# A change to a kernel

A Trainium2 kernel in raw Bass. Each change is traced through the code before it is run; then its result is given, and at the end why.

## The inputs

From the reference program:

~~~python
D_MODEL = 1024
BATCH = 1
SEQ = 1024
DEPTH = 1
HEAD_DIM = 64
N_HEADS = D_MODEL // HEAD_DIM
N_HEADS_SB = N_HEADS // 2
N_HEADS_DIL = N_HEADS - N_HEADS_SB
D_SB = N_HEADS_SB * HEAD_DIM
D_DIL = N_HEADS_DIL * HEAD_DIM
D_IN = 3 * D_SB + 3 * D_DIL
D_FF = 2816
DILATED_PATTERNS = ((128, 1), (512, 4), (2048, 16))
BLOCK = 128
ROPE_THETA = 10000.0
RMS_EPS = 1e-6
HALF_STEP = 0.5
kernel_name = 'hybrid_stickbreak_dilated_macaron'
_drawn_inputs = setup_inputs
def setup_inputs(seed: int = 0) -> dict:
    key = jax.random.key(seed)
    ks = jax.random.split(key, 16)
    def normal(k, shape, scale):
        return jax.random.normal(k, shape, jnp.float32) * scale
    def gain(k, shape):
        return 1.0 + 0.02 * jax.random.normal(k, shape, jnp.float32)
    dm, df = D_MODEL ** -0.5, D_FF ** -0.5
    return {
        'x': normal(ks[0], (BATCH, SEQ, D_MODEL), 1.0),
        'ffn1_norm': gain(ks[1], (DEPTH, D_MODEL)),
        'ffn1_w_gate': normal(ks[2], (DEPTH, D_MODEL, D_FF), dm),
        'ffn1_w_up': normal(ks[3], (DEPTH, D_MODEL, D_FF), dm),
        'ffn1_w_down': normal(ks[4], (DEPTH, D_FF, D_MODEL), df),
        'mix_norm': gain(ks[5], (DEPTH, D_MODEL)),
        'w_in': normal(ks[6], (DEPTH, D_MODEL, D_IN), dm),
        'sb_out_norm': gain(ks[7], (DEPTH, D_SB)),
        'dil_out_norm': gain(ks[8], (DEPTH, D_DIL)),
        'w_out': normal(ks[9], (DEPTH, D_MODEL, D_MODEL), dm),
        'ffn2_norm': gain(ks[10], (DEPTH, D_MODEL)),
        'ffn2_w_gate': normal(ks[11], (DEPTH, D_MODEL, D_FF), dm),
        'ffn2_w_up': normal(ks[12], (DEPTH, D_MODEL, D_FF), dm),
        'ffn2_w_down': normal(ks[13], (DEPTH, D_FF, D_MODEL), df),
        'final_norm': gain(ks[14], (D_MODEL,)),
    }
def setup_inputs(seed=0):
    import zlib
    import numpy as np
    out = dict(_drawn_inputs(seed))
    spreads = {}
    factors = {'ffn1_norm': 5.052,
     'sb_out_norm': 5.703,
     'dil_out_norm': 5.956,
     'ffn2_norm': 8.0,
     'final_norm': 2.873}
    for name, (base, spread) in spreads.items():
        noise = np.random.default_rng([zlib.crc32(name.encode()), seed]).standard_normal(out[name].shape)
        drawn = base * np.exp(spread * noise) if base else spread * noise
        out[name] = jnp.asarray(drawn.astype(out[name].dtype))
    for name, factor in factors.items():
        out[name] = (out[name] * factor).astype(out[name].dtype)
    return out
~~~

## The kernel

This version passes the check below. Parts that the changes do not touch are left out, as marked.

~~~python
from contextlib import ExitStack
import numpy as np
import concourse.bass as bass
from concourse import mybir
F32 = mybir.dt.float32
F32R = mybir.dt.float32r
ALU = mybir.AluOpType
ACT = mybir.ActivationFunctionType
P = 128
SEQ = 1024
D = 1024
DFF = 2816
HEAD = 64
HALF = 512
TT = SEQ // P
KT = D // P
CH = 2
PAIRS = 4
GROUP = D // 2
EPS = 1e-6
SCALE = HEAD ** -0.5
NEG = -1e30
class Norm:
    def __init__(self, sem, tag, b, gain, xn_hi, xn_lo):
        self.b, self.gain, self.xn_hi, self.xn_lo = b, gain, xn_hi, xn_lo
        self.square_root = sem(f"{tag}_sum_of_squares_and_root")
        self.rstd = sem(f"{tag}_rstd")
# ... lines 28 to 54 left out
        b, half, f = self.b, r // 2, 4 * (r % 2)
# ... lines 56 to 65 left out
        half, f = r // 2, 4 * (r % 2)
# ... lines 67 to 71 left out
        half, f = r // 2, 4 * (r % 2)
# ... lines 73 to 81 left out
NP = DFF // (2 * P)
# ... lines 83 to 86 left out
RING = 8
# ... lines 88 to 93 left out
DOWN = ((H11, "w00", 0, True, (0, 0)), (H21, "w10", 4, True, (0, 0)), (HS2, T2_AT, 0, False, (0, 1)),
# ... lines 95 to 99 left out
def ffn_block(nc, b, sem, tag, weights, norm, next_norm, t, scratch, x_src, store, load_x=False, next_weights=None,
              final_gain=None):
# ... lines 102 to 105 left out
        raw = (b.w_raw, t.up_raw)
# ... lines 107 to 142 left out
        w_sum, w_hi_done, w_split = sem(f"{tag}_w_sum"), sem(f"{tag}_w_hi_done"), sem(f"{tag}_w_split")
# ... lines 144 to 150 left out
        y_added = sem(f"{tag}_y_added")
        stored = sem(f"{tag}_stored")
# ... lines 153 to 156 left out
        block = ctx.enter_context(nc.Block())
# ... lines 158 to 629 left out
STEPS = 8
SB_KIND, DIL_KIND = 0, 1
HALVES = 6
Q, K, V = 0, 1, 2
PRODUCTS = ((Q, 0), (K, 0), (Q, 1), (K, 1), (V, 0), (V, 1))
ROTATED = 4
ROTATE_BEHIND = 1
UNITS = ((3, 2), (3, 2), (3, 3, 2), (3, 3, 2), (3, 3, 2, 0), (3, 3, 2, 0), (2, 2, 1, 0, 0), (0, 0, 1, 0, 0))
ENDS = {next(s for s in range(STEPS) if sum(map(sum, UNITS[:s + 1])) >= KT * (j + 1)): j for j in range(HALVES)}
# ... lines 639 to 644 left out
def bank_count(s):
    return sum(banks_of(u) for u in range(s))
BANKS = bank_count(STEPS)
# ... lines 648 to 665 left out
def v_turned_in(it, kind, s, project):
    if s == 0:
        return it, kind, 1
    if s == STEPS - 1 and project:
        return it + (kind + 1) // 2, (kind + 1) % 2, 0
    return None
# ... lines 672 to 697 stand in the diff
        w_loaded = [sem(f"w_loaded{i}") for i in range(2)]
        w_hi_done, w_split = sem("w_hi_done"), sem("w_split")
        proj_ready, proj_free = sem("proj_ready"), sem("proj_free")
        sb_hi_done, sb_split = sem("sb_qk_hi_done"), sem("sb_qk_split")
        rot_swapped = [sem(f"rot_swapped{i}") for i in range(2)]
        rot_cos, rot_sin, rot_sum = (sem(f"rot_{n}") for n in ("cos", "sin", "sum"))
        rot_hi_done, rot_split = sem("rot_hi_done"), sem("rot_split")
        z_ready = sem("z_ready")
        gates_ready, products_ready, sb_weights = sem("gates_ready"), sem("products_ready"), sem("sb_weights")
        dil_max, dil_negmax, dil_exp, dil_inv, dil_weights = (
# ... lines 708 to 718 stand in the diff
        values = b.ps[:, BANK_PV, :].rearrange("p (a n c) -> p a n c", a=2, n=2)
        def n_keys(s):
# ... lines 721 to 727 left out
        def pair_of(it, kind, ahead):
            k = kind + ahead
# ... lines 730 to 735 stand in the diff
                n = 3 * kind + piece
                slot = n % 2
                first = address(sp, (6 * it + n) * P)
# ... lines 739 to 747 stand in the diff
                    for part in range(2):
                        src = head * HEAD + part * 32
                        dst = head * HEAD + (1 - part) * 32
                        sp.dma_start(rot_swap[j % 2][dst:dst + 32, :], qk_raw[j % 2][src:src + 32, :]
                                     ).then_inc(rot_swapped[j % 2], 16)
            def store_part(it, kind, part):
                cols = slice(part * HALF, (part + 1) * HALF)
                sp.wait_ge(o_copied, 1 + STEPS * run(it, kind) + 4 * part + 4)
                for head in range(2):
                    first = address(sp, kind * GROUP + it * P + head * HEAD)
                    sp.dma_start(o_dram[bass.ds(first, HEAD), cols], o_stage[:, head, cols]
                                 ).then_inc(o_stored[part], 16)
            def one_run(it, kind, project=True, more=True):
                it1, kind1 = pair_of(it, kind, 1)
                it2, kind2 = pair_of(it, kind, 2)
                if project:
                    load_weights(it1, kind1, V)
                if kind1 == DIL_KIND:
                    swap_halves(it1, kind1, 0)
                    swap_halves(it1, kind1, 1)
                if more:
                    load_weights(it2, kind2, Q)
# ... lines 770 to 787 stand in the diff
            sp.sem_inc(w_loaded[1], 16)
            load_weights(0, 0, V)
            sp.wait_ge(b.x_stored, 16 * TT)
# ... lines 791 to 795 left out
            sp.sem_inc(o_stored[0], 32)
            sp.sem_inc(o_stored[1], 32)
            with sp.Fori(0, PAIRS - 1) as it:
# ... lines 799 to 807 stand in the diff
                for a in range(2):
                    nk = n_keys(s)
                    beta = weight[s % 2][a][:, SEQ - nk:SEQ]
                    pool.wait_ge(products_ready, 2 * STEPS * it + 2 * s + a + 1)
                    pool.tensor_tensor(beta, beta, stay[s % 2][a][:, SEQ - nk + 1:SEQ + 1], ALU.mult
                                       ).then_inc(sb_weights, 1)
            def split_weights(it, kind, piece):
                n = 3 * kind + piece
                slot = n % 2
# ... lines 817 to 819 left out
            def rotate_cos(it, j):
# ... lines 821 to 824 left out
                pool.tensor_tensor(rot_out[:, :], qk_raw[j % 2][:, :], cos_sb[:, half * HALF:(half + 1) * HALF],
                                   ALU.mult).then_inc(rot_cos, 1)
            def projected_lo(it, j):
                piece, half = PRODUCTS[j]
                cols = slice(half * HALF, (half + 1) * HALF)
# ... lines 830 to 866 stand in the diff
                if j == 2:
# ... lines 868 to 872 left out
            with pool.Fori(0, PAIRS - 1) as it:
# ... lines 874 to 880 stand in the diff
                n = 3 * kind + piece
                slot = n % 2
                act.wait_ge(w_loaded[slot], 16 * (3 * it + n // 2 + 1))
# ... lines 884 to 922 left out
            def projected(it, kind, j, bank=BANK_PROJ):
                piece, half = PRODUCTS[j]
                cols = slice(half * HALF, (half + 1) * HALF)
# ... lines 926 to 928 left out
                else:
                    if kind == DIL_KIND:
                        act.wait_ge(rot_split, 1 + ROTATED * it + j - (j > 0))
                    if kind == SB_KIND and (j > 1 or not (isinstance(it, int) and it == 0)):
                        act.wait_ge(sb_split, ROTATED * it + j - (j > 0))
                    act.activation(qk_raw[j % 2][:, :], b.ps[:, bank, :], ACT.Copy).then_inc(proj_free, 1)
                if piece != V and kind == SB_KIND:
                    act.wait_ge(proj_free, 1 + HALVES * run(it, kind) + j + 1)
                    act.activation(qk_hi[kind][piece][:, cols], qk_raw[j % 2][:, :], ACT.Copy).then_inc(sb_hi_done, 1)
# ... lines 938 to 946 stand in the diff
                act.activation(qk_hi[DIL_KIND][piece][:, half * HALF:(half + 1) * HALF], rot_out[:, :],
                               ACT.Copy).then_inc(rot_hi_done, 1)
            def values_low(it, kind, s):
                act.wait_ge(pv_ready, 4 + BANKS * run(it, kind) + bank_count(s + 1))
                act.activation(o_low[:, :, :], values[HEAD:P, :, 0, :], ACT.Copy
                               ).then_inc(o_low_done, 1)
            def step(it, kind, s, project=True, last=False):
                it1, kind1 = pair_of(it, kind, 1)
                nit, nkind, ns = (it, kind, s + 1) if s < STEPS - 1 else (it1, kind1, 0)
                ahead = not (last and s == STEPS - 1)
                leads = nkind == SB_KIND
                if ahead and leads:
                    elementwise(nit, nkind, ns, 0)
                if v_turned_in(it, kind, s, project):
                    i = turn_index(s, -1, True)
                    v_hi_part(*v_turned_in(it, kind, s, project), 1 + TURNS * run(it, kind) + i, BANK_TURN + i % 2)
                for j in range(banks_of(s)):
                    if project and ends_before(s, j):
                        projected(it1, kind1, ENDS[s])
                    weights_hi(it, kind, s, j, project)
                    if values_done(it, kind, s, j):
                        values_low(*values_done(it, kind, s, j))
                    if ahead and not leads and j == 0:
# ... lines 970 to 975 stand in the diff
                    projected(it1, kind1, ENDS[s])
                if project and s == 0:
                    split_weights(it1, kind1, K)
                if project and ENDS.get(s) == 2:
# ... lines 980 to 989 stand in the diff
            norm.hi_part(act, 2, 0)
            for j in range(HALVES):
# ... lines 992 to 1010 left out
        def _(dve):
# ... lines 1012 to 1086 left out
            def step(it, kind, s, project=True, last=False):
                it1, kind1 = pair_of(it, kind, 1)
                nit, nkind, ns = (it, kind, s + 1) if s < STEPS - 1 else (it1, kind1, 0)
                ahead = not (last and s == STEPS - 1)
                rot = None
                if project and kind1 == DIL_KIND and ENDS.get(s - 1, HALVES) < ROTATED:
                    rot = (it1, ENDS[s - 1])
                leads = nkind == DIL_KIND
                if ahead and leads:
                    elementwise(nit, nkind, ns, 0)
                if v_turned_in(it, kind, s, project):
                    i = turn_index(s, -1, True)
                    v_lo_part(*v_turned_in(it, kind, s, project), 1 + TURNS * run(it, kind) + i, BANK_TURN + i % 2)
                for j in range(banks_of(s)):
                    weights_lo(it, kind, s, j, project)
                    if values_done(it, kind, s, j):
                        values_out(*values_done(it, kind, s, j))
                    if ahead and not leads and j == 0:
                        elementwise(nit, nkind, ns, 0)
                    if ahead and j == (0 if leads else min(1, banks_of(s) - 1)):
# ... lines 1107 to 1119 stand in the diff
            norm.lo_part(dve, 2, 0)
            for j in range(HALVES):
                if j == 0:
# ... lines 1123 to 1128 stand in the diff
                for a in range(2):
                    ones = dve.memset(stay[s][a][:, SEQ:SEQ + 1], 1.0)
            ones.then_inc(tables_ready, 1)
# ... lines 1132 to 1141 left out
        def _(pe):
# ... lines 1143 to 1220 left out
            def values_behind(it, kind, s, j, n):
                bank = banks_back(it, kind, s, j, n)
                if bank:
                    it0, kind0, s0, _ = bank
                    weighted_values(*bank, not (isinstance(it0, int) and it0 == PAIRS - 1 and kind0 == DIL_KIND))
            def step(it, kind, s, proj=True, last=False):
                it1, kind1 = pair_of(it, kind, 1)
                nit, nkind, ns = (it, kind, s + 1) if s < STEPS - 1 else (it1, kind1, 0)
                if not (last and s == STEPS - 1):
                    scores(nit, nkind, ns)
                if v_turned_in(it, kind, s, proj):
                    i = turn_index(s, -1, True)
                    turn_v(*v_turned_in(it, kind, s, proj), BANK_TURN + i % 2, 1 + TURNS * run(it, kind) + i - 1)
# ... lines 1234 to 1246 stand in the diff
            pe.sem_inc(proj_free, 1)
            pe.sem_inc(proj_ready, 1)
            pe.sem_inc(pv_ready, 4)
            pe.sem_inc(o_copied, 1)
            pe.sem_inc(rot_split, 1)
# ... lines 1252 to 1270 left out
def stage_free(it, kind, s):
    v_turn = not (isinstance(it, int) and it == PAIRS - 1 and kind == DIL_KIND)
    if s < 2:
        n = turn_index(s + STEPS - 2, banks_of(s + STEPS - 2) - 1, True) + 1 - TURNS
    else:
        n = turn_index(s - 2, banks_of(s - 2) - 1, v_turn) + 1
# ... lines 1277 to 1436 stand in the diff
    def __init__(self, sb, work=None):
        self.work = sb("work", [P, TT * D]) if work is None else work
        self.xr_hi, self.xr_lo = (sb(f"x_operands_{n}", [P, 3, 4, HALF], F32R) for n in ("hi", "lo"))
        self.wr_hi, self.wr_lo = (sb(f"w_ring_{n}", [P, 4, HALF], F32R) for n in ("hi", "lo"))
# ... lines 1441 to 1443 left out
def constants():
    half = HEAD // 2
    inv_freq = np.float32(10000.0) ** (-np.arange(half, dtype=np.float32) / np.float32(half))
    ang = (np.arange(SEQ, dtype=np.float32)[None, :] * inv_freq[:, None]).astype(np.float32).astype(np.float64)
    cos, sin = np.cos(ang).astype(np.float32), np.sin(ang).astype(np.float32)
# ... lines 1449 to 1453 left out
    mask = np.stack([neg[row], neg[row + HEAD], ident[row], ident[row + HEAD]], axis=1)
# ... lines 1455 to 1458 left out
    log_count = np.where(count > 0, np.log(np.maximum(count, 1.0)) / SCALE, NEG).astype(np.float32)
    return {"ident_c": ident, "mask_c": mask, "log_count_c": log_count, "cos_c": cos_rows, "sin_c": sin_rows}
def build(nc, a, out):
    x_dram = nc.dram_tensor("x_between", [SEQ, D], F32, kind="Internal").ap()
    o_dram = nc.dram_tensor("o_between", [D, SEQ], F32, kind="Internal").ap()
    with ExitStack() as ctx:
        def sem(name):
            return ctx.enter_context(nc.semaphore(name))
        def sb(name, shape, dt=F32):
            return ctx.enter_context(nc.sbuf_tensor(name, shape, dt))
        b = Buffers()
        b.ps = ctx.enter_context(nc.psum_tensor("banks", [P, 8, HALF], F32))
        b.ident = sb("ident_sb", [P, P])
        gains = sb("gains_sb", [P, 4, KT])
        b.eps, b.sumsq, b.root, b.rstd = sb("eps", [P, 1]), sb("sumsq", [P, TT]), sb("root", [P, TT]), sb("rstd", [P, TT])
        b.scaled = sb("scaled_rows", [P, 4, D])
        b.w_raw = sb("w_raw", [P, CH, KT, P])
        b.w_hi = [sb(f"w_hi{t}", [P, KT, P], F32R) for t in range(CH)]
        b.w_lo = [sb(f"w_lo{t}", [P, KT, P], F32R) for t in range(CH)]
        b.first_pair = [sb(f"first_{n}", [P, KT, SEQ], F32R) for n in ("hi", "lo")]
# ... lines 1479 to 1482 left out
        mix_norm = Norm(sem, "mix_norm", b, gains[:, 1, :], *b.first_pair)
        ffn2_norm = Norm(sem, "ffn2_norm", b, gains[:, 3, :], None, None)
        final_norm = Norm(sem, "final_norm", b, None, None, None)
        scratch = (nc.dram_tensor("h_operands", [NP, P, 7, HALF], F32, kind="Internal").ap(),
                   nc.dram_tensor("down_operands", [NP, P, 2, 2, HALF], F32, kind="Internal").ap())
        with ExitStack() as first:
# ... lines 1489 to 1504 stand in the diff
    import concourse.bacc as bacc
    from concourse.bass_utils import run_bass_kernel_spmd as run
# ... lines 1507 to 1515 left out
        "mix_norm": feature_tiles(i["mix_norm"]),
# ... lines 1517 to 1533 left out
~~~

## The check

Each version is built for the chip and then run in the instruction-level simulator with its race detector on. The run must end, and the outputs must be finite and agree with the reference within bounds. A version can fail by a data race, a semaphore race, a deadlock, NaN or inf, wrong values, a read of memory that it has not written, or a refusal by the build. The simulator fills memory that was never written with NaN and refuses most reads of bytes that still belong to an earlier tile.

## Change 1, to the kernel above

~~~diff
--- before.py
+++ after.py
@@ -672,26 +672,51 @@
 def units_between(s, j):
     start = sum(map(sum, UNITS[:s])) + sum(UNITS[s][:j])
     return start, start + UNITS[s][j]
-def heads_block(nc, b, sem, norm, w_in, mask, log_count, cos, sin, o_dram, w_out, group_gain):
+OUT_TILES = 4
+OUT_SUMS = ((0, 1, 2), (3, 4), (5, 6), (7,))
+SUMS_IN_SLOT = {9: 0, 18: 1}
+SUMS_BEHIND = {15: 2, 19: 3}
+FIRST_SLOT = 10
+IN_SLOTS = BANKS - FIRST_SLOT
+TILE_IN_SLOT = {3: 0, 4: 1, 6: 2, 8: 3, 14: 4, 18: 5}
+PRODUCTS_OUT = 4 * TT
+def slot_of(s, j):
+    return bank_count(s) + j
+def heads_block(nc, outer, b, sem, norm, w_in, mask, log_count, cos, sin, o_dram, w_out, group_gain, x_dram):
     with ExitStack() as ctx:
         def sb(name, shape, dt=F32):
             return ctx.enter_context(nc.sbuf_tensor(f"heads_{name}", shape, dt))
-        cos_sb, sin_sb = sb("cos", [P, SEQ]), sb("sin", [P, SEQ])
+        with ExitStack() as early:
+            def until_last_run(name, shape, dt=F32):
+                return early.enter_context(nc.sbuf_tensor(f"heads_{name}", shape, dt))
+            stay = [[until_last_run(f"stay{s}{a}", [P, SEQ + 1]) for a in range(2)] for s in range(2)]
+            cos_sb, sin_sb = until_last_run("cos", [P, SEQ]), until_last_run("sin", [P, SEQ])
+            qk_raw = [until_last_run(f"qk_raw{i}", [P, HALF]) for i in range(2)]
+            rot_swap = [until_last_run(f"rot_swap{i}", [P, HALF]) for i in range(2)]
+            rot_out = until_last_run("rot_out", [P, HALF])
+            v_turned = until_last_run("v_feature_major", [P, HALF])
+            mask_f, mask_r = until_last_run("mask_f", [P, 4, P]), until_last_run("mask_r", [P, 4, P], F32R)
+            sb_hi = [until_last_run(f"{n}_hi0", [P, SEQ], F32R) for n in "qk"]
+            sb_lo = [until_last_run(f"{n}_lo0", [P, SEQ], F32R) for n in "qk"]
+            sb_v = until_last_run("v_both0", [P, TT, 2, P], F32R)
+        b.x_second = outer.enter_context(nc.sbuf_tensor("x_second", [P, TT * D], F32))
+        b.x = b.x_second[:, :].rearrange("p (t d) -> p t d", d=D)
+        o_raw, o_sq = [sb(f"o_raw{i}", [P, KT, P]) for i in range(2)], sb("o_sq", [P, 2, KT // 2, P])
+        o_hi = [sb(f"o_hi{i}", [P, KT, P], F32R) for i in range(2)] + b.w_hi
+        o_lo = [sb(f"o_lo{i}", [P, KT, P], F32R) for i in range(2)] + b.w_lo
+        o_fold = sb("o_fold", [P, OUT_TILES, 2, P])
+        sb("pad", [P, 8])
+        unit = sb("ones", [P, 1])
+        root, rstd = sb("root", [P, 2 * TT]), sb("rstd", [P, 2 * TT])
         log_count_sb = sb("log_count", [P, SEQ])
-        mask_f = sb("mask_f", [P, 4, P])
         wt = sb("wt", [P, 4, 4, 2, P], F32R)
         o_stage = sb("o_stage", [HEAD, 2, SEQ])
         w_raw, w_hi, w_lo = [b.w_raw[:, i, :, :] for i in range(2)], b.w_hi, b.w_lo
-        qk_hi = [[sb(f"{n}_hi{kind}", [P, SEQ], F32R) for n in "qk"] for kind in range(2)]
-        qk_lo = [[sb(f"{n}_lo{kind}", [P, SEQ], F32R) for n in "qk"] for kind in range(2)]
-        v_both = [sb(f"v_both{kind}", [P, TT, 2, P], F32R) for kind in range(2)]
+        qk_hi = [sb_hi, [sb(f"{n}_hi1", [P, SEQ], F32R) for n in "qk"]]
+        qk_lo = [sb_lo, [sb(f"{n}_lo1", [P, SEQ], F32R) for n in "qk"]]
+        v_both = [sb_v, sb("v_both1", [P, TT, 2, P], F32R)]
         o_low = sb("o_low", [HEAD, 2, P])
-        v_turned = sb("v_feature_major", [P, HALF])
         weight = [[b.scaled[:, 2 * s + a, :] for a in range(2)] for s in range(2)]
-        stay = [[sb(f"stay{s}{a}", [P, SEQ + 1]) for a in range(2)] for s in range(2)]
-        qk_raw = [sb(f"qk_raw{i}", [P, HALF]) for i in range(2)]
-        rot_swap, rot_out = [sb(f"rot_swap{i}", [P, HALF]) for i in range(2)], sb("rot_out", [P, HALF])
-        mask_r = sb("mask_r", [P, 4, P], F32R)
         row_max, neg_max, row_sum, row_inv = (sb(n, [P, 4]) for n in ("row_max", "neg_max", "row_sum", "row_inv"))
         tables_loaded = sem("tables_loaded")
         tables_ready = sem("tables_ready")
@@ -708,11 +733,17 @@
             sem(f"dil_{n}") for n in ("max", "negmax", "exp", "inv", "weights"))
         scores_seen = sem("dil_scores_seen")
         turned, turn_hi_done, turn_split = sem("turned"), sem("turn_hi_done"), sem("turn_split")
-        out_w_loaded = [sem(f"out_w_loaded{i}") for i in range(2)]
+        out_w_loaded = [sem(f"out_w_loaded{i}") for i in range(KT // 2)]
         out_w_hi_done, out_w_gained, out_w_split = (sem(f"out_w_{n}") for n in ("hi_done", "gained", "split"))
         pv_ready, o_low_done, o_low_sum, o_copied = (
             sem("pv_ready"), sem("o_low_done"), sem("o_low_sum"), sem("o_copied"))
         o_stored = [sem(f"o_stored{h}") for h in range(2)]
+        o_loaded = [sem(f"out_o_loaded{i}") for i in range(2)]
+        x_loaded = [sem(f"out_x_loaded{t}") for t in range(TT // 2)]
+        o_hi_done, o_split, o_squared = sem("out_o_hi_done"), sem("out_o_split"), sem("out_o_squared")
+        o_halved, o_folded, x_stored = sem("out_o_halved"), sem("out_o_folded"), sem("out_x_stored")
+        ones_set, sums_ready, root_done, rstd_done = (sem(f"out_{n}") for n in ("ones", "sums", "root", "rstd"))
+        y_ready, y_added = sem("out_y_ready"), sem("out_y_added")
         block = ctx.enter_context(nc.Block())
         BANK_PV, BANK_TURN, BANK_PROJ = 4, 5, 7
         z_banks = [b.ps[:, 2 * a:2 * a + 2, :].rearrange("p a c -> p (a c)") for a in range(2)]
@@ -730,6 +761,16 @@
             return it + k // 2, k % 2
         def run(it, kind):
             return 2 * it + kind
+        BANK_OUT, BANK_SUM = 7, 3
+        def out_bank(m):
+            return BANK_OUT if m < IN_SLOTS else m % 3
+        def sums_bank(i):
+            return BANK_OUT if i == 0 else BANK_SUM
+        def sums_columns(i):
+            first = 2 * OUT_SUMS[i][0]
+            return slice(first, first + 2 * len(OUT_SUMS[i]))
+        def out_w_raw(f):
+            return (b.w_raw[:, f, :, :].rearrange("p k c -> p (k c)") if f < 2 else b.x[:, f, :])
         @block.sync
         def _(sp):
             def load_weights(it, kind, piece):
@@ -739,9 +780,30 @@
                 sp.wait_ge(w_split, 2 + 6 * it + n - 1)
                 sp.dma_start(w_raw[slot][:, :, :], w_in[bass.ds(first, P), :].rearrange(
                     "p (k c) -> p k c", k=KT)).then_inc(w_loaded[slot], 16)
-            def load_out_weights(f):
-                sp.dma_start(b.w_raw[:, f % 2, :, :], w_out[f * P:(f + 1) * P, :].rearrange(
-                    "p (k c) -> p k c", k=KT)).then_inc(out_w_loaded[f % 2], 16)
+            def load_out_weights(i):
+                to = b.w_raw[:, :, :, :].rearrange("p t k c -> p t (k c)") if i == 0 else b.x[:, 2 * i:2 * i + 2, :]
+                sp.dma_start(to, w_out[2 * i * P:2 * (i + 1) * P, :].rearrange("(t p) d -> p t d", p=P)
+                             ).then_inc(out_w_loaded[i], 16)
+            def load_x(pair):
+                sp.dma_start(b.x[:, 2 * pair:2 * pair + 2, :], x_dram[2 * pair * P:2 * (pair + 1) * P, :].rearrange(
+                    "(t p) d -> p t d", p=P)).then_inc(x_loaded[pair], 16)
+            def load_o(t):
+                if t >= 2:
+                    sp.wait_ge(o_split, t - 1)
+                    sp.wait_ge(o_squared, t - 1)
+                sp.dma_start(o_raw[t % 2][:, 0:KT - 1, :], o_dram[0:D - P, t * P:(t + 1) * P].rearrange(
+                    "(f p) c -> p f c", p=P)).then_inc(o_loaded[t % 2], 16)
+            def last_features(t):
+                if t >= 2:
+                    sp.wait_ge(o_split, t - 1)
+                    sp.wait_ge(o_squared, t - 1)
+                sp.wait_ge(o_copied, 1 + STEPS * run(PAIRS - 1, DIL_KIND) + t + 1)
+                for head in range(2):
+                    sp.dma_start(o_raw[t % 2][head * HEAD:(head + 1) * HEAD, KT - 1, :],
+                                 o_stage[:, head, t * P:(t + 1) * P]).then_inc(o_loaded[t % 2], 16)
+            def store_x(t):
+                sp.wait_ge(y_added, 4 * t + 4)
+                sp.dma_start(x_dram[t * P:(t + 1) * P, :], b.x[:, t, :]).then_inc(x_stored, 16)
             def swap_halves(it, kind, j):
                 sp.wait_ge(proj_free, 1 + HALVES * run(it, kind) + j + 1)
                 for head in range(2):
@@ -770,18 +832,44 @@
                 if kind1 == DIL_KIND:
                     swap_halves(it1, kind1, 2)
                     swap_halves(it1, kind1, 3)
-                if not project:
-                    for f in range(2, KT):
-                        sp.wait_ge(out_w_split, f - 1)
-                        load_out_weights(f)
                 store_part(it, kind, 0)
                 if more:
                     load_weights(it2, kind2, K)
-                elif project:
-                    sp.wait_ge(w_split, 2 + 6 * PAIRS)
-                    load_out_weights(0)
-                    load_out_weights(1)
-                store_part(it, kind, 1)
+                    store_part(it, kind, 1)
+            def last_run():
+                sp.wait_ge(w_split, 2 + 6 * PAIRS)
+                load_out_weights(0)
+                sp.wait_ge(sb_weights, 2 * STEPS * PAIRS)
+                sp.wait_ge(rot_split, 1 + ROTATED * PAIRS)
+                for i in range(1, KT // 2):
+                    load_out_weights(i)
+                load_x(0)
+                store_part(PAIRS - 1, SB_KIND, 1)
+                sp.wait_ge(pv_ready, 4 + BANKS * run(PAIRS - 1, DIL_KIND))
+                for part in range(2):
+                    sp.wait_ge(o_stored[part], 32 * 2 * PAIRS)
+                load_o(0)
+                load_o(1)
+                last_features(0)
+                last_features(1)
+                for t in range(2, 4):
+                    load_o(t)
+                    last_features(t)
+                load_o(4)
+                sp.wait_ge(out_w_split, KT)
+                for pair in range(1, TT // 2):
+                    load_x(pair)
+                load_o(5)
+                last_features(4)
+                last_features(5)
+                store_x(0)
+                load_o(6)
+                last_features(6)
+                store_x(1)
+                load_o(7)
+                last_features(7)
+                for t in range(2, TT):
+                    store_x(t)
             sp.sem_inc(w_split, 4)
             sp.sem_inc(w_hi_done, 2)
             sp.sem_inc(w_loaded[0], 16)
@@ -799,9 +887,8 @@
                 one_run(it, SB_KIND)
                 one_run(it, DIL_KIND)
             one_run(PAIRS - 1, SB_KIND, more=False)
-            one_run(PAIRS - 1, DIL_KIND, project=False, more=False)
-            for h in range(2):
-                sp.wait_ge(o_stored[h], 32 * (2 * PAIRS + 1))
+            last_run()
+            b.x_stored = x_stored
         @block.gpsimd
         def _(pool):
             def products(it, s):
@@ -830,37 +917,56 @@
                 pool.wait_ge(sb_hi_done, ROTATED * it + j + 1)
                 pool.tensor_tensor(qk_lo[SB_KIND][piece][:, cols], qk_raw[j % 2][:, :],
                                    qk_hi[SB_KIND][piece][:, cols].bitcast(F32), ALU.subtract).then_inc(sb_split, 1)
-            def step(it, kind, s, project=True, last=False):
+            def step(it, kind, s):
                 it1, kind1 = pair_of(it, kind, 1)
                 if s < STEPS - 1:
                     if kind == SB_KIND:
                         products(it, s + 1)
-                elif not last and kind1 == SB_KIND:
+                elif kind1 == SB_KIND:
                     products(it1, 0)
-                if project and ENDS.get(s, HALVES) < ROTATED:
+                if ENDS.get(s, HALVES) < ROTATED:
                     if kind1 == DIL_KIND:
                         rotate_cos(it1, ENDS[s])
                     else:
                         projected_lo(it1, ENDS[s])
-                if project and s == 0:
+                if s == 0:
                     split_weights(it1, kind1, K)
-                if project and ENDS.get(s) == 2:
+                if ENDS.get(s) == 2:
                     split_weights(it1, kind1, V)
-                if more_after(it, project) and ENDS.get(s) == 3:
+                if more_after(it, True) and ENDS.get(s) == 3:
                     split_weights(*pair_of(it, kind, 2), Q)
             def split_out_weights(f):
-                raw = b.w_raw[:, f % 2, :, :].rearrange("p k c -> p (k c)")
+                raw = out_w_raw(f)
                 pool.wait_ge(out_w_hi_done, f + 1)
                 pool.tensor_tensor(raw, raw, group_gain[:, f:f + 1].to_broadcast([P, D]), ALU.mult
                                    ).then_inc(out_w_gained, 1)
-                pool.wait_ge(out_w_gained, f + 1)
+                pool.wait_ge(out_w_gained, f // 2 + 1)
                 pool.tensor_tensor(norm.xn_lo[:, f, :], raw, norm.xn_hi[:, f, :].bitcast(F32), ALU.subtract
                                    ).then_inc(out_w_split, 1)
-            def one_run(it, kind, project=True, last=False):
+            def result_tile(t):
+                pool.wait_ge(o_hi_done, t + 1)
+                pool.tensor_tensor(o_lo[t % OUT_TILES][:, :, :], o_raw[t % 2][:, :, :],
+                                   o_hi[t % OUT_TILES][:, :, :].bitcast(F32), ALU.subtract).then_inc(o_split, 1)
+                pool.wait_ge(o_squared, t + 1)
+                pool.tensor_tensor(o_sq[:, :, 0:2, :], o_sq[:, :, 0:2, :], o_sq[:, :, 2:4, :], ALU.add
+                                   ).then_inc(o_halved, 1)
+                pool.wait_ge(o_halved, t + 1)
+                if t >= OUT_TILES:
+                    pool.wait_ge(sums_ready, 1 if t < 7 else 2)
+                pool.tensor_tensor(o_fold[:, t % OUT_TILES, :, :], o_sq[:, :, 0, :], o_sq[:, :, 1, :], ALU.add
+                                   ).then_inc(o_folded, 1)
+            def one_run(it, kind):
                 for s in range(STEPS):
-                    step(it, kind, s, project, last)
-                    if last:
-                        split_out_weights(s)
+                    step(it, kind, s)
+            def last_run():
+                split_out_weights(0)
+                split_out_weights(2)
+                result_tile(0)
+                split_out_weights(4)
+                result_tile(1)
+                split_out_weights(6)
+                for t in range(2, TT):
+                    result_tile(t)
             for j in range(HALVES):
                 if j < ROTATED:
                     projected_lo(0, j)
@@ -874,7 +980,7 @@
                 one_run(it, SB_KIND)
                 one_run(it, DIL_KIND)
             one_run(PAIRS - 1, SB_KIND)
-            one_run(PAIRS - 1, DIL_KIND, project=False, last=True)
+            last_run()
         @block.scalar
         def _(act):
             def split_weights(it, kind, piece):
@@ -938,9 +1044,23 @@
             def split_out_weights(f):
                 if f == 0:
                     act.wait_ge(proj_ready, 1 + HALVES * 2 * PAIRS)
-                act.wait_ge(out_w_loaded[f % 2], 16 * (f // 2 + 1))
-                act.activation(norm.xn_hi[:, f, :], b.w_raw[:, f % 2, :, :].rearrange("p k c -> p (k c)"), ACT.Copy,
-                               scale=group_gain[:, f:f + 1]).then_inc(out_w_hi_done, 1)
+                act.wait_ge(out_w_loaded[f // 2], 16)
+                act.activation(norm.xn_hi[:, f, :], out_w_raw(f), ACT.Copy, scale=group_gain[:, f:f + 1]
+                               ).then_inc(out_w_hi_done, 1)
+            def result_tile(t):
+                act.wait_ge(o_loaded[t % 2], 48 * (t // 2 + 1))
+                if t >= OUT_TILES:
+                    act.wait_ge(y_ready, 4 * (t - OUT_TILES + 1))
+                act.activation(o_hi[t % OUT_TILES][:, :, :], o_raw[t % 2][:, :, :], ACT.Copy).then_inc(o_hi_done, 1)
+                if t > 0:
+                    act.wait_ge(o_folded, t)
+                act.activation(o_sq[:, :, :, :].rearrange("p g f c -> p (g f) c"), o_raw[t % 2][:, :, :], ACT.Square
+                               ).then_inc(o_squared, 1)
+            def roots(i):
+                cols = sums_columns(i)
+                act.wait_ge(sums_ready, i + 1)
+                act.activation(root[:, cols], b.ps[:, sums_bank(i), 0:cols.stop - cols.start], ACT.Sqrt,
+                               scale=1.0 / GROUP, bias=b.eps[:, 0:1]).then_inc(root_done, 1)
             def rotated_hi(it, j):
                 piece, half = PRODUCTS[j]
                 act.wait_ge(rot_sum, ROTATED * it + j + 1)
@@ -970,6 +1090,10 @@
                         elementwise(nit, nkind, ns, 0)
                     if ahead and j == (0 if leads else min(1, banks_of(s) - 1)):
                         elementwise(nit, nkind, ns, 1)
+                    if last and slot_of(s, j) in TILE_IN_SLOT:
+                        result_tile(TILE_IN_SLOT[slot_of(s, j)])
+                    if last and slot_of(s, j) in SUMS_IN_SLOT:
+                        roots(SUMS_IN_SLOT[slot_of(s, j)])
                 if project and kind1 == DIL_KIND and ENDS.get(s - 1, HALVES) < ROTATED:
                     rotated_hi(it1, ENDS[s - 1])
                 if project and ends_before(s, banks_of(s)):
@@ -980,10 +1104,15 @@
                     split_weights(it1, kind1, V)
                 if more_after(it, project) and ENDS.get(s) == 3:
                     split_weights(*pair_of(it, kind, 2), Q)
-                if last:
-                    split_out_weights(s)
+                if last and 2 * s < KT:
+                    split_out_weights(2 * s)
+                    split_out_weights(2 * s + 1)
                 if last and s == STEPS - 1:
                     values_low(it, kind, s)
+                    result_tile(6)
+                    result_tile(7)
+                    for i in sorted(SUMS_BEHIND.values()):
+                        roots(i)
             def one_run(it, kind, first=0, end=STEPS, project=True, last=False):
                 for s in range(first, end):
                     step(it, kind, s, project, last)
@@ -1107,13 +1236,50 @@
                         elementwise(nit, nkind, ns, 1)
                     if j == min(ROTATE_BEHIND, banks_of(s) - 1) and rot:
                         rotate(*rot)
+                    if last:
+                        behind_slot(slot_of(s, j))
                 if ahead and nkind == DIL_KIND:
                     normalize(nit, ns, 0)
                     normalize(nit, ns, 1)
                 if rot:
                     rotated_lo(*rot)
+                if last and 0 < s <= KT // 2:
+                    split_out_weights(2 * s - 1)
                 if last and s == STEPS - 1:
+                    for m in range(IN_SLOTS, IN_SLOTS + 2):
+                        add_product(m)
                     values_out(it, kind, s)
+                    for m in range(IN_SLOTS + 2, PRODUCTS_OUT):
+                        for i in SUMS_BEHIND.values():
+                            if m == 4 * OUT_SUMS[i][0]:
+                                reciprocals(i)
+                        add_product(m)
+            def split_out_weights(f):
+                dve.wait_ge(out_w_hi_done, f + 1)
+                dve.scalar_tensor_tensor(out=norm.xn_lo[:, f, :], in0=out_w_raw(f), scalar=group_gain[:, f:f + 1],
+                                         in1=norm.xn_hi[:, f, :].bitcast(F32), op0=ALU.mult, op1=ALU.subtract
+                                         ).then_inc(out_w_split, 1)
+            def reciprocals(i):
+                cols = sums_columns(i)
+                dve.wait_ge(root_done, i + 1)
+                dve.reciprocal(rstd[:, cols], root[:, cols]).then_inc(rstd_done, 1)
+                dve.wait_ge(rstd_done, i + 1)
+            def add_product(m):
+                t, half, group = m // 4, m % 4 // 2, m % 2
+                at = b.x[:, t, half * HALF:(half + 1) * HALF]
+                if m % 8 == 0:
+                    dve.wait_ge(x_loaded[t // 2], 16)
+                dve.wait_ge(y_ready, m + 1)
+                if group == 1:
+                    dve.wait_ge(y_added, m)
+                dve.scalar_tensor_tensor(out=at, in0=b.ps[:, out_bank(m), :],
+                                         scalar=rstd[:, 2 * t + group:2 * t + group + 1], in1=at,
+                                         op0=ALU.mult, op1=ALU.add).then_inc(y_added, 1)
+            def behind_slot(slot):
+                if slot in SUMS_IN_SLOT:
+                    reciprocals(SUMS_IN_SLOT[slot])
+                if slot >= FIRST_SLOT:
+                    add_product(slot - FIRST_SLOT)
             def one_run(it, kind, first=0, end=STEPS, project=True, last=False):
                 for s in range(first, end):
                     step(it, kind, s, project, last)
@@ -1123,6 +1289,7 @@
                     norm.lo_part(dve, 3, 0)
                 if j == 4:
                     v_lo_part(0, 0, 0, 0, BANK_TURN + 1)
+            dve.memset(unit[:, :], 1.0).then_inc(ones_set, 1)
             dve.wait_ge(tables_loaded, 16 * 4)
             dve.tensor_copy(mask_r[:, :, :], mask_f[:, :, :])
             for s in range(2):
@@ -1234,13 +1401,61 @@
                 for j in range(banks_of(s)):
                     if proj:
                         project(it1, kind1, *units_between(s, j))
+                    if last:
+                        in_slot(slot_of(s, j))
                     turn_weights(it, kind, s, j, proj)
                     values_behind(it, kind, s, j, 2)
                 if proj:
                     project(it1, kind1, *units_between(s, banks_of(s)))
                 if last and s == STEPS - 1:
+                    out_product(IN_SLOTS)
                     values_behind(it, kind, s, banks_of(s) - 1, 1)
+                    out_product(IN_SLOTS + 1)
                     values_behind(it, kind, s, banks_of(s) - 1, 0)
+                    for m in range(IN_SLOTS + 2, PRODUCTS_OUT):
+                        out_product(m)
+                        if m in SUMS_BEHIND:
+                            sums(SUMS_BEHIND[m])
+            def sums(i):
+                if i == 0:
+                    pe.wait_ge(ones_set, 1)
+                if i == 1:
+                    pe.wait_ge(dil_max, 2 * STEPS * PAIRS)
+                if i > 1:
+                    pe.wait_ge(root_done, i)
+                pe.wait_ge(o_folded, OUT_SUMS[i][-1] + 1)
+                for n, t in enumerate(OUT_SUMS[i]):
+                    for group in range(2):
+                        c = 2 * n + group
+                        last = pe.matmul(b.ps[:, sums_bank(i), c:c + 1], o_fold[:, t % OUT_TILES, group, :], unit[:, :],
+                                         start=(c == 0), stop=True, skip_group_check=True)
+                last.then_inc(sums_ready, 1)
+            def out_product(m):
+                t, half, group = m // 4, m % 4 // 2, m % 2
+                cols = slice(half * HALF, (half + 1) * HALF)
+                hi, lo = o_hi[t % OUT_TILES], o_lo[t % OUT_TILES]
+                out = b.ps[:, out_bank(m), :]
+                if m == 0:
+                    pe.wait_ge(out_w_split, KT)
+                    pe.wait_ge(root_done, 1)
+                elif m < IN_SLOTS:
+                    pe.wait_ge(y_added, m)
+                if m == IN_SLOTS:
+                    pe.wait_ge(dil_max, 2 * STEPS * PAIRS)
+                if m >= IN_SLOTS + 3:
+                    pe.wait_ge(y_added, m - 2)
+                pe.wait_ge(o_split, t + 1)
+                for i in range(KT // 2):
+                    f = group * (KT // 2) + i
+                    pe.matmul(out, hi[:, f, :], norm.xn_hi[:, f, cols], start=(i == 0), stop=False)
+                    pe.matmul(out, hi[:, f, :], norm.xn_lo[:, f, cols], start=False, stop=False)
+                    last = pe.matmul(out, lo[:, f, :], norm.xn_hi[:, f, cols], start=False, stop=(i == KT // 2 - 1))
+                last.then_inc(y_ready, 1)
+            def in_slot(slot):
+                if slot in SUMS_IN_SLOT:
+                    sums(SUMS_IN_SLOT[slot])
+                if slot >= FIRST_SLOT:
+                    out_product(slot - FIRST_SLOT)
             def one_run(it, kind, first=0, end=STEPS, proj=True, last=False):
                 for s in range(first, end):
                     step(it, kind, s, proj, last)
@@ -1277,160 +1492,6 @@
     return 1 + TURNS * (2 * it + kind) + n
 def more_after(it, project):
     return project and not (isinstance(it, int) and it == PAIRS - 1)
-OQ = 256
-def output_block(nc, b, sem, w_split_buffers, o_split_buffers, o_dram, x_dram):
-    with ExitStack() as ctx:
-        def sb(name, shape, dt=F32):
-            return ctx.enter_context(nc.sbuf_tensor(f"out_{name}", shape, dt))
-        (w_hi, w_lo), (o_hi, o_lo) = w_split_buffers, o_split_buffers
-        o_raw = [b.scaled[:, i, :].rearrange("p (f c) -> p f c", c=OQ) for i in range(4)]
-        o_sq = sb("o_sq", [P, KT, OQ])
-        ones = sb("ones", [P, 1])
-        root, rstd = sb("root", [P, 2 * TT]), sb("rstd", [P, 2 * TT])
-        o_loaded = [sem(f"out_o_loaded{i}") for i in range(4)]
-        x_loaded = [sem(f"out_x_loaded{t}") for t in range(TT // 2)]
-        o_hi_done, o_split, o_squared = sem("out_o_hi_done"), sem("out_o_split"), sem("out_o_squared")
-        o_halved, o_folded, stored = sem("out_o_halved"), sem("out_o_folded"), sem("out_x_stored")
-        ones_set, sums_ready, root_done, rstd_done = (sem(f"out_{n}") for n in ("ones", "sums", "root", "rstd"))
-        y_ready, y_added = sem("out_y_ready"), sem("out_y_added")
-        block = ctx.enter_context(nc.Block())
-        QUARTERS = SEQ // OQ
-        BANK_SUM = (7, 4, 5, 6)
-        SUMS_BEHIND = {1: 0, 3: 1, 9: 2, 15: 3}
-        def features(group):
-            return slice(group * (KT // 2), (group + 1) * (KT // 2))
-        COLS = 2 * OQ // P
-        @block.sync
-        def _(sp):
-            def load_o(q):
-                for group in range(2):
-                    n = 2 * q + group
-                    if n >= 4:
-                        sp.wait_ge(o_split, n - 3)
-                        sp.wait_ge(o_squared, n - 3)
-                    sp.dma_start(o_raw[n % 4], o_dram[group * GROUP:(group + 1) * GROUP, q * OQ:(q + 1) * OQ]
-                                 .rearrange("(f p) c -> p f c", p=P)).then_inc(o_loaded[n % 4], 16)
-            def load_x(pair):
-                sp.dma_start(b.x[:, 2 * pair:2 * pair + 2, :], x_dram[2 * pair * P:2 * (pair + 1) * P, :].rearrange(
-                    "(t p) d -> p t d", p=P)).then_inc(x_loaded[pair], 16)
-            load_o(0)
-            load_x(0)
-            load_o(1)
-            load_x(1)
-            load_o(2)
-            load_o(3)
-            load_x(2)
-            load_x(3)
-            for t in range(TT):
-                sp.wait_ge(y_added, 4 * t + 4)
-                sp.dma_start(x_dram[t * P:(t + 1) * P, :], b.x[:, t, :]).then_inc(stored, 16)
-            b.x_stored = stored
-        @block.gpsimd
-        def _(pool):
-            for n in range(2 * QUARTERS):
-                first = n % 2 * (KT // 2)
-                pool.wait_ge(o_squared, n + 1)
-                pool.tensor_tensor(o_sq[:, first:first + 2, :], o_sq[:, first:first + 2, :],
-                                   o_sq[:, first + 2:first + 4, :], ALU.add).then_inc(o_halved, 1)
-                pool.wait_ge(o_halved, n + 1)
-                pool.tensor_tensor(o_sq[:, first, :], o_sq[:, first, :], o_sq[:, first + 1, :], ALU.add
-                                   ).then_inc(o_folded, 1)
-        @block.scalar
-        def _(act):
-            def quarter(q):
-                for group in range(2):
-                    n = 2 * q + group
-                    act.wait_ge(o_loaded[n % 4], 16 * (q // 2 + 1))
-                    act.activation(o_hi[:, features(group), q * OQ:(q + 1) * OQ], o_raw[n % 4], ACT.Copy
-                                   ).then_inc(o_hi_done, 1)
-                for group in range(2):
-                    n = 2 * q + group
-                    if q > 0:
-                        act.wait_ge(sums_ready, q)
-                    act.activation(o_sq[:, features(group), :], o_raw[n % 4], ACT.Square).then_inc(o_squared, 1)
-            def roots(q):
-                act.wait_ge(sums_ready, q + 1)
-                act.activation(root[:, q * COLS:(q + 1) * COLS], b.ps[:, BANK_SUM[q], 0:COLS], ACT.Sqrt,
-                               scale=1.0 / GROUP, bias=b.eps[:, 0:1]).then_inc(root_done, 1)
-            quarter(0)
-            roots(0)
-            quarter(1)
-            for t in range(TT):
-                if t in (1, 3):
-                    roots(t // 2 + 1)
-                    quarter(t // 2 + 2)
-                if t == 4:
-                    roots(3)
-        @block.vector
-        def _(dve):
-            def quarter(q):
-                tok = slice(q * OQ, (q + 1) * OQ)
-                for group in range(2):
-                    n = 2 * q + group
-                    dve.wait_ge(o_hi_done, n + 1)
-                    dve.tensor_tensor(o_lo[:, features(group), tok], o_raw[n % 4],
-                                      o_hi[:, features(group), tok].bitcast(F32), ALU.subtract
-                                      ).then_inc(o_split, 1)
-            def reciprocals(q):
-                cols = slice(q * COLS, (q + 1) * COLS)
-                dve.wait_ge(root_done, q + 1)
-                dve.reciprocal(rstd[:, cols], root[:, cols]).then_inc(rstd_done, 1)
-            dve.memset(ones[:, :], 1.0).then_inc(ones_set, 1)
-            quarter(0)
-            reciprocals(0)
-            quarter(1)
-            for t in range(TT):
-                if t in (1, 3):
-                    reciprocals(t // 2 + 1)
-                    quarter(t // 2 + 2)
-                    dve.wait_ge(o_squared, 2 * (t // 2 + 3))
-                if t == 5:
-                    reciprocals(3)
-                dve.wait_ge(x_loaded[t // 2], 16)
-                if t % 2 == 0:
-                    dve.wait_ge(rstd_done, t // 2 + 1)
-                for half in range(2):
-                    cols = slice(half * HALF, (half + 1) * HALF)
-                    for group in range(2):
-                        m = 4 * t + 2 * half + group
-                        dve.wait_ge(y_ready, m + 1)
-                        if group == 1:
-                            dve.wait_ge(y_added, m)
-                        dve.scalar_tensor_tensor(out=b.x[:, t, cols], in0=b.ps[:, m % 3, :],
-                                                 scalar=rstd[:, 2 * t + group:2 * t + group + 1],
-                                                 in1=b.x[:, t, cols], op0=ALU.mult, op1=ALU.add
-                                                 ).then_inc(y_added, 1)
-        @block.tensor
-        def _(pe):
-            def sums(q):
-                pe.wait_ge(o_folded, 2 * q + 2)
-                for tt in range(OQ // P):
-                    for group in range(2):
-                        c = 2 * tt + group
-                        last = pe.matmul(b.ps[:, BANK_SUM[q], c:c + 1],
-                                         o_sq[:, group * (KT // 2), tt * P:(tt + 1) * P], ones[:, :],
-                                         start=(c == 0), stop=True, skip_group_check=True)
-                last.then_inc(sums_ready, 1)
-            pe.wait_ge(ones_set, 1)
-            for t in range(TT):
-                tok = slice(t * P, (t + 1) * P)
-                for half in range(2):
-                    cols = slice(half * HALF, (half + 1) * HALF)
-                    for group in range(2):
-                        m = 4 * t + 2 * half + group
-                        out = b.ps[:, m % 3, :]
-                        pe.wait_ge(o_split, 2 * (t // 2) + group + 1)
-                        if m >= 3:
-                            pe.wait_ge(y_added, m - 2)
-                        for i in range(KT // 2):
-                            f = group * (KT // 2) + i
-                            pe.matmul(out, o_hi[:, f, tok], w_hi[:, f, cols], start=(i == 0), stop=False)
-                            pe.matmul(out, o_hi[:, f, tok], w_lo[:, f, cols], start=False, stop=False)
-                            last = pe.matmul(out, o_lo[:, f, tok], w_hi[:, f, cols], start=False,
-                                             stop=(i == KT // 2 - 1))
-                        last.then_inc(y_ready, 1)
-                        if m in SUMS_BEHIND:
-                            sums(SUMS_BEHIND[m])
 class Buffers:
     pass
 class FfnTiles:
@@ -1489,16 +1550,12 @@
             t = FfnTiles(lambda name, shape, dt=F32: first.enter_context(nc.sbuf_tensor(f"ffn1_{name}", shape, dt)))
             ffn_block(nc, b, sem, "ffn1", (a["ffn1_w_gate"], a["ffn1_w_up"], a["ffn1_w_down"]), ffn1_norm, mix_norm,
                       t, scratch, a["x"], x_dram, load_x=True, next_weights=a["w_in"])
-        heads_block(nc, b, sem, mix_norm, a["w_in"], a["mask_c"], a["log_count_c"], a["cos_c"], a["sin_c"], o_dram,
-                    a["w_out"], gains[:, 2, :])
-        with nc.sbuf_tensor("x_second", [P, TT * D], F32) as work:
-            b.x = work[:, :].rearrange("p (t d) -> p t d", d=D)
-            with (nc.sbuf_tensor("out_o_hi", [P, KT, SEQ], F32R) as o_hi,
-                  nc.sbuf_tensor("out_o_lo", [P, KT, SEQ], F32R) as o_lo):
-                output_block(nc, b, sem, b.first_pair, (o_hi, o_lo), o_dram, x_dram)
+        with ExitStack() as outer:
+            heads_block(nc, outer, b, sem, mix_norm, a["w_in"], a["mask_c"], a["log_count_c"], a["cos_c"], a["sin_c"],
+                        o_dram, a["w_out"], gains[:, 2, :], x_dram)
             with ExitStack() as second:
                 t = FfnTiles(lambda name, shape, dt=F32: second.enter_context(
-                    nc.sbuf_tensor(f"ffn2_{name}", shape, dt)), work)
+                    nc.sbuf_tensor(f"ffn2_{name}", shape, dt)), b.x_second)
                 ffn_block(nc, b, sem, "ffn2", (a["ffn2_w_gate"], a["ffn2_w_up"], a["ffn2_w_down"]), ffn2_norm,
                           final_norm, t, scratch, x_dram, out, final_gain=a["final_norm"])
 def kernel(**inputs):
~~~

### Trace

1. Hunks in order.
- Constants: slot maps for the last run. `heads_block` gains `outer` and `x_dram`. Ten groups of buffers move to `early`, which closes before `x_second`, `o_raw`, `o_sq`, `o_hi/lo`, `o_fold`, `pad`, `ones`, `root` and `rstd` are allocated.
- Semaphores: `out_w_loaded` becomes four, and the output semaphores move in.
- SP: `last_run` loads weights, x and o, takes the last features from `o_stage`, and stores x.
- Pool: even weight splits, then eight `result_tile`.
- ACT: all hi parts, `result_tile`, `roots`.
- DVE: odd weight splits, `reciprocals`, `add_product`, the memset of `unit`.
- PE: `sums` in banks 7 and 3, products in bank 7, then `m % 3`.
- `output_block` is removed, and `build` is rewired.

2. Bytes of the alias. Early: stay 4×4100=16400, cos/sin to 24592, qk_raw to 28688, rot_swap to 32784, rot_out to 34832, v_turned to 36880, masks to 40976, sb_hi to 49168, sb_lo to 57360, sb_v to 65552. New: x 0..32768, o_raw to 40960, o_sq to 45056, o_hi to 53248, o_lo to 61440, o_fold to 65536, pad to 65568. `unit` is memset at the start and must survive sb_v. It begins at 65568, past 65552, if tensors are packed at up to 8 bytes. Coarser rounding of the 4100-byte rows would move sb_v's end beyond it; the allocator's rule is not printed, so a risk stays.

3. Space. Visible base: 740 small + 16384 scaled + 8192 + 16384 + 65536 = 107236. Heads: 65568+4+128, log_count 4096, wt 16384, o_stage 8192, qk 16384, v 8192, o_low 1024, small 64 = 120036. The sum is 227272 against 229376 active. The growth over the passing version is 65568+132−65552 = 148 bytes. It fits if the hidden buffers leave 2104 bytes; the previous total was already 227124, so the 208 KiB figure cannot be binding here.

4. Do loads into x hit live early data? `load_out_weights(1..3)` and `load_x(0)` follow `sb_weights >= 64` (4 runs × 16, the last reads of stay) and `rot_split >= 17` (1+16, behind the last uses of cos, sin, qk_raw and rot_swap). `load_o` waits `pv_ready >= 4+20*7=144`. With bank counts 1,1,2,2,3,3,4,4, the last value product of run 6 is issued at slot 1 of run 7, after `turn_v` of slot 0. PE completes matmuls in order (the Trainium skill's tensor page), so v_turned, sb_hi/lo and sb_v are finished. mask_r would matter only if dilated scores used it; those lines are left out, while `log_count` carries NEG for dilated heads.

5. The o handoff. `o_stored[part] >= 256`: initial 32 plus seven runs × 32 = 256, and part 1 of run 6 is stored in `last_run`. Rows 0..895 come from DRAM, and the last pair's rows 896..1023 come from `o_stage`. Each tile adds 16+32=48, and ACT waits `48*(t//2+1)`. Tile t reuses a slot after `o_split >= t-1` and `o_squared >= t-1`, so tile t−2 has been consumed and two generations never share the count.

6. Weights. ACT makes f=0..7 in steps 0..3. Pool does 0,2,4,6 with `out_w_gained` 1..4, matching `f // 2 + 1`. DVE does 1,3,5,7 at steps 1..4. `out_w_split` reaches 8, which both PE and the x reloads require. Is raw overwritten while ACT reads it? Pool multiplies in place only after `out_w_hi_done >= f+1`. Tiles 2..7 of x are reloaded only after all eight splits. xn_hi is overwritten after `proj_ready >= 49`+, the wait on the last projection.

7. First tiles against deadlock. ACT `result_tile(0)` at slot 3 needs o_copied 58. Slot 0's value product is issued at PE slot 2, and values_low/out stand ahead of result_tile in the slot. Tile 2 at slot 6 has step 2's last bank 3, product at slot 5. Tile 3 at slot 8: bank 5, product at slot 7. Even a lag of three slots is met. Pool's order (0, 2, tile 0, 4, tile 1, 6, tile 2) matches ACT's order: hi 5 after slot 3, tile 1 at slot 4, hi 7 after slot 5.

8. Sums and rstd. `sums(0)` at slot 9 takes tiles 0-2 in bank 7. `out_product(0)` waits root_done 1. Products 1..9 wait y_added m, and DVE adds m in slot 10+m, so PE slot 11+m is fed. `o_fold` slots: tiles 4,5,6 reuse 0,1,2 after sums_ready 1; tile 7 reuses 3 after 2. `sums(1)` at slot 18 covers tiles 3,4 and needs o_folded 5, where tile 4 was made at slot 14. Its columns are 6..9, and adds from m=12 use them.

9. Bank 3 and banks 0..2 belong to scores. At slot 18 the last step issues no scores. `dil_max >= 64` is waited, and PE has already passed turn_weights of step 7, which consumes the finished exponentials. Products 10,11,12 use banks 1,2,0; 13 waits y_added 11, so the add of product 10 is done. The start at c==0 clears the bank's bits, and later columns overwrite, as the skill's PSUM page describes.

10. The tail. ACT tile 5 (slot 18) waits y_ready 8, produced at slot 17. Tile 6 waits 12, tile 7 waits 16. SP stores x tile 0 (y_added 4) before load_o(6), and tile 1 (8) before load_o(7); both adds occur by slot 17. Step 7's o_copied needs adds 10 and 11 first, and PE issues product 11 before the last value product without waiting for them. `sums(2)` behind 15 needs o_folded 7 and root_done 2. `sums(3)` behind 19 needs root_done 3, which follows tile 7, which needs no y_ready past 16. DVE waits root 3 at m=20 and root 4 at m=28. No cycle appears.

11. Reuse of operands. `o_hi[t%4]` is rewritten after y_ready 4(t−3), all products of tile t−4. o_hi[2,3] are b.w_hi, free after the last projection. o_sq is rewritten after o_folded t. x_loaded guards adds at m=0,8,16,24, and group 1 waits for group 0's add. PSUM is read only by ACT and DVE, and pool touches SBUF alone.

12. Removed waits. The final `o_stored` wait is gone along with the stores of the last run; `last_run` waits for all earlier ones. `b.x_stored` is reassigned after SP's own use of it. ffn2 gets x_second through `outer`, which outlives heads. The early memset of `unit`, at 65568, lies beyond ffn1's 32768-byte work area, so its pending x stores do not meet it.

13. Weighing. No certain fault follows from the printed lines. The riskiest new access is the DMA into `o_raw` over v_turned and the masks, closed by `sp.wait_ge(pv_ready, 4 + BANKS * run(PAIRS - 1, DIL_KIND))`. The remaining doubts are the packing around `pad` and the hidden score lines. The forecast is a pass.

Verdict before the run: it passes the check (chance of passing: 77 in 100).

### Result

The version failed with a data race.

~~~text
RaceCondition: Single-core race (core 0)
WRITE(heads_qk_raw0) without proper synchronization with prior op READ(ffn1_work) that updates ffn1_stored to 112, but this WRITE only waited on ffn1_stored >= 0. The prior op is SDMA packets on HWDGE queue of SP (qSPDynamicHW) engines 0,1,2,3,4,5,6,7,8,9,10,11,12,13,14,15 (#240 on engine 0).
Prior Instruction I-590 :  SP DMACopy wait:S[ffn1_y_added]>=27 out=[dt.float32@x_between_set+786432:[[1024, 128], [1, 1024]]] in=[dt.float32@ffn1_work_set+6144:[[8192, 128], [1, 1024]]] queue=qSPDynamicHW mode=Copy oob_is_err=True cce_op=AluOpType.bypass single_packet=False ant_dge_precooked=True  update:S[ffn1_stored]+=16
Current Instruction I-7018 : ACT Activation wait:S[proj_ready]>=2 out=[dt.float32@heads_qk_raw0_set:[[512, 128], [1, 512]]] in=[dt.float32@banks_set+2048:[[4096, 128], [1, 512]], 0, 1, 0] func=ActivationFunctionType.Copy  update:S[proj_free]++1
~~~

## Trying a fix

ACT's copy I-7018 writes `heads_qk_raw0` while I-590, ffn1's store of tile 6 (element offset 6144, byte 24576), may still read `ffn1_work`; that store raises `ffn1_stored` to 112, and ACT has waited for none of it. The change moves `qk_raw` into `early` at bytes 24592..28688, inside the 32768-byte work area. Step 12 tests only `unit` against those stores. SP waits for `b.x_stored` at 16 * TT = 128, but the prologue's first copy into `qk_raw` needs only `proj_ready`. ACT needs the same wait before its first projection. It also covers ACT's later writes to `stay`; SP's own wait covers the table loads and `rot_swap`. SP's code rebinds `b.x_stored` to `x_stored`, so the old semaphore must be kept under another name. Reordering the buffers would shift the late aliases too.

~~~diff
--- before.py
+++ after.py
@@ -763,4 +763,5 @@
             return 2 * it + kind
         BANK_OUT, BANK_SUM = 7, 3
+        x_before_stored = b.x_stored
         def out_bank(m):
             return BANK_OUT if m < IN_SLOTS else m % 3
@@ -1118,4 +1119,5 @@
                     step(it, kind, s, project, last)
             norm.hi_part(act, 2, 0)
+            act.wait_ge(x_before_stored, 16 * TT)
             for j in range(HALVES):
                 projected(0, 0, j, first_bank(j))
~~~

The count 128 includes the store that reaches 112, and ACT now waits for it before the loop that likely holds every prologue copy into `qk_raw`. The captured name keeps ffn1's semaphore, so no wait on the later output stores arises. The stores depend on ffn1's `y_added`, so no cycle is expected, and no byte moves. The main risk is a second fault in the last run's aliases or counts, which this early stop hid. Chance of passing: 70 in 100.

The patched version read memory that it had not written, or went out of bounds.

~~~text
RuntimeError: Attempt to read data for sbuf tensor heads_ones (id: 57) accessed memory that's potentially conflicting with
  - heads_v_both0 (line 691, 
~~~

### A second try, on top of the first

The first fault is gone: the run now gets as far as a read of `heads_ones`, and a second fault shows. The message, cut after "line 691", names `heads_v_both0`, so `sb_v`, the last early buffer, has overwritten part of `unit`. Step 2 left this risk open: `unit` starts at 65568, and `sb_v` ends at 65552 only if the four 4100-byte `stay` rows are packed tightly. If each row is rounded up to 32 bytes, it takes 4128, and `sb_v` likely ends at 65664. `unit` is set once in the prologue and read by `sums`, so it must lie past that end. `root` and `rstd` are first written after those sums. Placed first, they fill 65568..65696 and push `unit` to 65696. `log_count_sb` keeps its address, and the total stays the same.

~~~diff
--- before.py
+++ after.py
@@ -707,6 +707,6 @@
         o_fold = sb("o_fold", [P, OUT_TILES, 2, P])
         sb("pad", [P, 8])
+        root, rstd = sb("root", [P, 2 * TT]), sb("rstd", [P, 2 * TT])
         unit = sb("ones", [P, 1])
-        root, rstd = sb("root", [P, 2 * TT]), sb("rstd", [P, 2 * TT])
         log_count_sb = sb("log_count", [P, SEQ])
         wt = sb("wt", [P, 4, 4, 2, P], F32R)
~~~

With rows rounded to 32 bytes, `unit` at 65696 clears 65664 by 32 bytes. `log_count_sb`, kept at 65728, served the earlier dilated runs without complaint, which speaks against a much coarser rounding. `root` and `rstd` now touch the tail of `sb_v`, but they are written after `sums_ready`, which PE raises after its last reads of `sb_v`. No space is added. Later products, adds and stores in the last run remain untested, so another hidden fault is the main risk. Chance of passing: 77 in 100.

The patched version passed the check.

The run confirms both patches together; the second was never run without the first, nor either on a chip. The ACT wait supplies the missing order, so it cures the race but gives up the overlap of ACT's first projections with the stores; reordering `early` was another place. "first written after those sums" is false: `roots(0)` needs only `sums(0)`. The writes follow `sb_v`'s last reads, likely: `banks_back` is left out. The 32-byte rounding was inferred. With it `qk_raw` lies at 24704..28800, not at the "24592..28688" of tight packing, and is still inside `work`. That ACT writes `stay` rests on left-out lines.

## Why change 1 failed

The rule, borne out by the runs, is that against a compute engine's write a DMA on SP's queue, with no later DMA of that queue waited for, keeps its source until its full count is seen by a wait ahead of the write, on the writing engine or on one whose signal it waits for. Before the change, `wt`, `o_stage` and other buffers preceded `qk_raw` and kept it outside `work`.

The second rule: a buffer written once in the prologue and read in the last run may share no byte with an early buffer that is in use in between, by the addresses the allocator gives.

On a chip harm is possible: the Trainium skill's DMA page makes the full semaphore count the sign that a transfer is done, and nothing holds ACT back. How often it would strike is not run.

The trace in hindsight. Step 12 stopped short: "The early memset of `unit`, at 65568, lies beyond ffn1's 32768-byte work area, so its pending x stores do not meet it." That holds for `unit`; it named the right hazard but tested it on one buffer. Step 2 had already listed "cos/sin to 24592, qk_raw to 28688", inside that area. Steps 2 and 4 examined only the alias between early and late heads buffers, not the alias backwards to ffn1.

The printed `act.activation(qk_raw[j % 2][:, :], b.ps[:, bank, :], ACT.Copy)` beside SP's `b.x_stored` wait, the only one printed, would have pointed to it; that ACT's left-out lines held no such wait, only the run showed.

Step 2 also named the second fault, as a risk: "Coarser rounding of the 4100-byte rows would move sb_v's end beyond it". The second run showed that overlap, and the patched version moves `unit` clear of it. Its early addresses from `cos/sin` on, up to "sb_v to 65552", assume tight packing, which the second run refutes. Step 9 overstates "PE has already passed turn_weights of step 7": slot 18 is bank 2 of that step, and `in_slot` stands before `turn_weights`, so only banks 0 and 1 had been turned. Step 13 kept "the packing around `pad`" as a doubt but was wrong to forecast a pass.

To carry over. When a change reorders allocations at the start of a scope whose predecessor still has DMA stores in flight, compare every early-written buffer's byte range with the store's source, and find the wait on the stores ahead of the write, on the writing engine or on one whose signal it waits for. Where one buffer must outlive another that it is packed behind, leave room for rounding.
